# A change to a kernel

A Trainium2 kernel in raw Bass. Each change is traced through the code before it is run; then its result is given, and at the end why.

## The inputs

From the reference program:

~~~python
D_MODEL = 1024
BATCH = 1
SEQ = 256
DEPTH = 2
HEAD_DIM = 64
N_HEADS = D_MODEL // HEAD_DIM
SB_HEADS = N_HEADS // 4
DIL_HEADS = N_HEADS - SB_HEADS
DIL_PATTERNS = ((128, 1), (512, 4), (2048, 16))
DIL_GROUP_HEADS = DIL_HEADS // len(DIL_PATTERNS)
OUT_WIDTH = (SB_HEADS + DIL_GROUP_HEADS) * HEAD_DIM
BLOCK = 128
N_BUCKETS = 32
MAX_DISTANCE = 2048
D_FF = 2816
RWKV_HEAD = 64
RWKV_HEADS = D_MODEL // RWKV_HEAD
D_DECAY_LORA = 64
D_AAA_LORA = 64
D_GATE_LORA = 160
NORM_EPS = 1e-6
GN_EPS = 64e-5
NEG_INF = -1e30
N_EVEN = (DEPTH + 1) // 2
N_ODD = DEPTH // 2
D_PLE = 256
D_POOL = 512
D_CONV = D_MODEL - D_POOL
POOL_WINDOWS = (2, 4, 8, 16)
N_POOL_GROUPS = len(POOL_WINDOWS)
POOL_GROUP_DIM = D_POOL // N_POOL_GROUPS
CONV_WIDTH = 31
D_IN_PROJ = D_POOL + 2 * D_CONV
D_FF_DENSE = 2816
N_EXPERTS = 8
TOP_K = 2
D_FF_EXPERT = 3584
N_DENSE = (DEPTH + 1) // 2
N_MOE = DEPTH // 2
DEEPNORM_ALPHA = (2.0 * DEPTH) ** 0.25
DEEPNORM_BETA = (8.0 * DEPTH) ** -0.25
def setup_inputs(seed=0):
    out = dict(first_inputs(seed))
    for name, value in second_inputs(seed + 1).items():
        if name != "x":
            out[name + "_2"] = value
    return out
def setup_inputs(seed=0):
    import zlib
    import numpy as np
    out = dict(_drawn_inputs(seed))
    spreads = {}
    factors = {'attn_q_norm': 7.901,
     'attn_k_norm': 7.716,
     'rw_w1': 8.0,
     'rw_w2': 8.0,
     'rw_a2': 2.903,
     'rw_kk': 80.579,
     'rw_lnx_b': 8.0,
     'pool_scale_2': 23.347,
     'conv_b_2': 6.582,
     'conv_ln_g_2': 27.573,
     'conv_ln_b_2': 29.994}
    for name, (base, spread) in spreads.items():
        noise = np.random.default_rng([zlib.crc32(name.encode()), seed]).standard_normal(out[name].shape)
        drawn = base * np.exp(spread * noise) if base else spread * noise
        out[name] = __import__('jax').numpy.asarray(drawn.astype(out[name].dtype))
    for name, factor in factors.items():
        out[name] = (out[name] * factor).astype(out[name].dtype)
    return out
~~~

## The kernel

This version passes the check below. Parts that the changes do not touch are left out, as marked.

~~~python
from contextlib import ExitStack
import numpy as np
import concourse.bass as bass
from concourse import mybir
F32 = mybir.dt.float32
F32R = mybir.dt.float32r
ALU = mybir.AluOpType
ACT = mybir.ActivationFunctionType
AX_X = mybir.AxisListType.X
P = 128
D = 1024
T = 256
KT = D // P
TT = T // P
# ... lines 15 to 19 left out
HEAD = 64
# ... lines 21 to 23 left out
N_GROUPS = len(DIL_PATTERNS)
# ... lines 25 to 29 left out
RW_CHUNK = 64
# ... lines 31 to 36 left out
ALPHA = 4.0 ** 0.25
ARENA = 23296
RAW_SLOTS = 3
MORE_SLOTS = 2
MORE_RAW_AT = 9 * KT * T
AFTER_MIXES = {("rw_wo", 3): ("rw_wv", 3, 4), ("ffn_w_gate", 33): ("rw_wk", 3, 7), ("ffn_w_up", 33): ("rw_wr", 3, 8)}
# ... lines 43 to 49 stand in the diff
    ("attn_q_norm", 1), ("attn_k_norm", 1), ("pool_scale_2", 8), ("conv_w_2", 2 * CONV_WIDTH * 4),
    ("conv_b_2", 8), ("conv_ln_g_2", 8), ("conv_ln_b_2", 8), ("ln1_g_2", 16), ("ln1_b_2", 16),
    ("ln2_g_2", 16), ("ln2_b_2", 16), ("router_w_2", KT * N_EXPERTS),
]
PARAM_AT = {}
N_PARAM = 0
# ... lines 56 to 67 left out
N_LOGIT = P + 2 * P
def constant_arrays():
    row, col = np.arange(P)[:, None], np.arange(P)[None, :]
    c = np.zeros((P, N_CONST), np.float32)
    def put(name, value):
        at = CONST_AT[name]
# ... lines 74 to 84 left out
    put("restart", (np.arange(T)[None, :] % RW_CHUNK) != 0)
    before = (row < col).astype(np.float32)
    stick = np.concatenate([before, np.ones((P, P), np.float32), before], axis=1)
    dil = []
    for tile in range(TT):
        keys = np.arange(P * (tile + 1))[None, :]
        dist = tile * P + row - keys
        for window, r in DIL_PATTERNS:
            ok = (dist >= 0) & (dist <= window) & (dist % r == 0)
# ... lines 94 to 104 stand in the diff
    pick = np.zeros((N_EXPERTS, N_EXPERTS, P), np.float32)
    pick[np.arange(N_EXPERTS), np.arange(N_EXPERTS), :] = 1.0
    return {"consts": c, "stick_mask": stick, "dilated_mask": dil, "rwkv_masks": rw,
            "moe_tables": np.concatenate([(row < col).astype(np.float32), np.broadcast_to(col, (P, P)).astype(np.float32)],
                                         axis=1),
            "inverse_count": np.ascontiguousarray(count), "expert_rows": pick.reshape(N_EXPERTS, -1)}
def bucket_of_distance():
    d = np.arange(T)
    large = 16 + (np.log(np.maximum(d, 1) / 16.0) / np.log(MAX_DISTANCE / 16.0) * 16).astype(np.int64)
# ... lines 114 to 116 left out
    def several(name, first, n, split=True):
# ... lines 118 to 159 left out
    def step(self, name):
        self.count += 1
        if self.counted:
            assert self.value[name] == self.count, (name, self.value[name], self.count)
        else:
            assert name not in self.value, name
            self.value[name] = self.count
        return self.semaphore, 1
    def at(self, name):
        return self.semaphore, self.value[name] if self.counted else 1
# ... lines 170 to 183 left out
class Kernel:
    def __init__(self, nc, ctx, dram, out):
# ... lines 186 to 191 left out
        def track(name):
            self.tracks.append(Track(sem(name)))
# ... lines 194 to 205 left out
        hidden_hi, self.hidden_scratch = sb_rounded("hidden_hi", 4 * T)
        self.hidden = hidden_hi, sb("hidden_lo", 4 * T, F32R)
        self.x = sb("x_T", KT * T)
        at = nc.sbuf_base
        self.xn = sb("normed_T", KT * T)
        other_hi = nc.alloc_sbuf_tensor_at("other_source_hi", [P, KT * T], F32R, offset=at)
        at = nc.sbuf_base
        self.sq = sb("squares", KT * T)
        self.other_source = other_hi, nc.alloc_sbuf_tensor_at("other_source_lo", [P, KT * T], F32R, offset=at)
        self.arena_at = nc.sbuf_base
        self.arena = sb("arena", ARENA)
# ... lines 217 to 223 left out
        self.bank = [ctx.enter_context(nc.psum_tensor(f"bank{i}", [P, 512], F32)) for i in range(8)]
# ... lines 225 to 244 left out
        self.pair_mm = [track(f"pair{i}_products_done") for i in range(PAIRS)]
        self.pair_act = [track(f"pair{i}_scalar_done") for i in range(PAIRS)]
        self.pair_dve = [track(f"pair{i}_vector_done") for i in range(PAIRS)]
        self.pair_pool = [track(f"pair{i}_gpsimd_done") for i in range(PAIRS)]
# ... lines 249 to 272 left out
        first = min(n for n, (name, _, _) in enumerate(self.stream) if name.startswith("exp_"))
        self.first_wide = first
        turn = [RAW_SLOTS + i for i in range(MORE_SLOTS)] + [(first - len(AFTER_MIXES) + i) % RAW_SLOTS for i in range(RAW_SLOTS)]
        self.slot, self.landing, self.before = [], [], []
# ... lines 277 to 297 left out
    def col(self, name, i=0):
        return self.param[:, PARAM_AT[name] + i:PARAM_AT[name] + i + 1]
    def con(self, name):
        at = CONST_AT[name]
# ... lines 302 to 307 left out
        at = slice((j % HALVES) * HALF, (j % HALVES + 1) * HALF)
        return self.w_hi[:, at], self.w_lo[:, at]
    def taken(self, name, i, part=1):
# ... lines 311 to 314 left out
    n, part = k.halves[j]
    return k.raw_slots[k.slot[n]][:, part * HALF:(part + 1) * HALF]
def ahead(k, name, i, part, done, most=HALVES):
    n = k.unit[name, i]
    if part is None:
        before = [j for j, (m, _) in enumerate(k.halves) if m < n]
# ... lines 321 to 326 left out
def split_hi(k, name, i, part=None, most=HALVES):
    for j in ahead(k, name, i, part, k.hi_done, most):
# ... lines 329 to 334 left out
        k.act.copy(k.weights(j)[0], raw_half(k, j)).then_inc(k.w_hi_ready, 1)
        k.hi_done = j + 1
def split_lo(k, name, i, part=None, most=HALVES):
# ... lines 338 to 345 left out
def mm(k, dst, lhsT, rhs, start, stop, shared=False):
    return k.pe.matmul(dst, lhsT, rhs, start=start, stop=stop, skip_group_check=shared)
def mm3(k, dst, w, at, src, src_at, start, stop, shared, moving_weights=False):
    for i, (a, b) in enumerate(((0, 0), (0, 1), (1, 0))):
        lhsT, rhs = (src[b][:, src_at], w[a][:, at]) if moving_weights else (w[a][:, at], src[b][:, src_at])
        ins = mm(k, dst, lhsT, rhs, start and i == 0, stop and i == 2, shared)
    return ins
def source_hi(k, fill, i, piece, width=T, src_hi=None):
    src_hi = src_hi or k.src_hi
    k.act.copy(blk(k.source[0], i, width), piece).then_inc(*src_hi.step((fill, i)))
def source_lo(k, fill, i, piece, width=T, src_hi=None, src=None):
# ... lines 357 to 362 left out
def squares_scalar(k, f, z, n_k, ready):
    for i in range(n_k):
        ready(i)
        k.act.activation(blk(k.sq, i), blk(z, i), ACT.Square).then_inc(*k.norm_roots.step((f, "square", i)))
# ... lines 367 to 369 left out
        ins = mm(k, k.bank[bank][:, 0:T], k.con("ones"), blk(k.sq, i), i == 0, i == n_k - 1)
# ... lines 371 to 387 left out
        ins = mm(k, k.bank[bank][:, 0:T], k.con("ones"), blk(z, i), i == 0, i == n_k - 1)
# ... lines 389 to 449 left out
def ffn_tensor(k, f, tr, names, first, n, late=False):
    gate_name, up_name, down_name = names
    for i in range(n):
        banks = unit_banks(k, i)
        for part, name in ((0, gate_name), (1, up_name)):
# ... lines 455 to 471 left out
        if late and i == 0:
            k.pe.wait_ge(k.consts_landed, 16)
            k.pe.wait_ge(*k.square_sum.at((f, 1)))
            mm(k, k.bank[7][:, 0:T], k.con("ones"), blk(k.sq, 0), True, True).then_inc(*k.norm_sums.step((f, "square")))
# ... lines 476 to 492 left out
def ffn_scalar(k, f, tr, names, first, n, late=False):
    gate_name, up_name, down_name = names
    def silus(i):
        for b in range(2):
            piece = blk(k.act_buf, 2 * (i % 2) + b)
            k.act.wait_ge(*tr.hidden.at((f, i, b, "gate" if late else "gate_sum")))
            k.act.activation(piece, piece, ACT.Silu).then_inc(*tr.gates.step((f, i, b, "silu")))
    def low(i, b, tile, part):
        bank = unit_banks(k, i)[b][part]
        k.act.copy(blk(tile, 2 * (i % 2) + b), bank[:, T:2 * T]).then_inc(*tr.gates.step((f, i, b, ("gate", "up")[part])))
# ... lines 503 to 527 left out
def ffn_vector(k, f, tr, names, first, n, late=False):
# ... lines 529 to 533 left out
    def total(i, b, tile, part, name):
        piece = blk(tile, 2 * (i % 2) + b)
# ... lines 536 to 538 left out
    for i in range(n):
# ... lines 540 to 556 left out
        for b in range(2):
            j = 2 * (i % 2) + b
            piece = blk(k.act_buf, j)
# ... lines 560 to 588 left out
EXPERT_UNITS = D_FF_EXPERT // CHUNK
# ... lines 590 to 633 left out
def project_tensor(k, name, i, bank, fill=None, tokens_first=False, between=None):
# ... lines 635 to 665 left out
        at = 3 * A
# ... lines 667 to 676 left out
        self.slot = [self.work[:, 8 * T + i * cols:8 * T + (i + 1) * cols] for i in range(4)]
# ... lines 678 to 736 left out
    for tt in range(TT):
# ... lines 738 to 747 left out
    at = slice((MERGED_AT + 2 * u + s) * T, (MERGED_AT + 2 * u + s + 1) * T)
    for c in blocks:
        ins = mm3(k, k.bank[OUT_BANKS[c // 2]][:, (c % 2) * T:(c % 2 + 1) * T], k.weights(j), slice(c * P, (c + 1) * P),
                  k.source, at, u == 0 and s == 0 and c % 2 == 0, u == 1 and s == 1, True)
# ... lines 752 to 756 left out
    bank = k.bank[SUMS_BANK]
    k.pe.wait_ge(*k.square_sum.at(("attn", 1)))
    mm(k, bank[:, 0:T], k.con("ones"), blk(k.sq, 0), True, True)
    for tt in range(TT):
        ins = mm(k, bank[:, T + tt:T + tt + 1], k.sq[:, tt * P:(tt + 1) * P], k.con("ones")[:, 0:1], True, True)
    ins.then_inc(*k.norm_sums.step(("attn", "square")))
def stick_scores_tensor(k, a, h):
    rows, block, bank = slice(HEAD * (h % 2), HEAD * (h % 2) + HEAD), h // 2, k.bank[h]
# ... lines 765 to 771 left out
    bank, plus, between = k.bank[h], a.slot[h][:, N_LOGIT:2 * N_LOGIT], a.slot[h][:, 2 * N_LOGIT:3 * N_LOGIT]
# ... lines 773 to 779 left out
    rows, bank, wt = slice(HEAD * (h % 2), HEAD * (h % 2) + HEAD), k.bank[h], a.slot[h][:, 3 * N_LOGIT:4 * N_LOGIT]
# ... lines 781 to 790 left out
    for tt in (1, 0):
# ... lines 792 to 802 left out
def dilated_turn_tensor(k, a, j):
    for tt in (1, 0):
        n, lw = N_GROUPS * (tt + 1), a.task(j, tt)[:, 0:N_GROUPS * T]
        k.pe.wait_ge(*k.at_dve.at(("share", j, tt)))
        for p in range(n):
            ins = k.pe.transpose(task_banks(k, j, tt)[p // 4][:, p % 4 * P:(p % 4 + 1) * P], lw[:, p * P:(p + 1) * P],
                                 k.con("ident"))
            if p in (3, n - 1):
                ins.then_inc(*k.at_mm.step(("turned", j, tt, p // 4)))
def dilated_values_tensor(k, a, j):
    rows = slice(HEAD * (j % 2), HEAD * (j % 2) + HEAD)
    for tt in (1, 0):
        n, pt = N_GROUPS * (tt + 1), a.task(j, tt)[:, N_GROUPS * T:2 * N_GROUPS * T]
        k.pe.wait_ge(*k.at_act.at(("turned", j, tt, (n - 1) // 4)))
# ... lines 817 to 848 left out
        bank = k.bank[unit_bank(i)]
# ... lines 850 to 898 left out
        for tt in (1, 0):
# ... lines 900 to 908 left out
def dilated_exp_scalar(k, a, j):
    for tt in (1, 0):
        width, w4 = N_GROUPS * P * (tt + 1), a.task(j, tt)
        small = w4[:, 2 * N_GROUPS * T:2 * N_GROUPS * T + 4]
        k.act.wait_ge(*k.at_dve.at(("least", j, tt)))
        k.act.activation(w4[:, 0:width], w4[:, 0:width], ACT.Exp, bias=small[:, 1:2], scale=1.0,
                         accum_out=small[:, 2:3]).then_inc(*k.at_act.step(("exp", j, tt)))
def dilated_turn_scalar(k, a, j):
    for tt in (1, 0):
        n, pt = N_GROUPS * (tt + 1), a.task(j, tt)[:, N_GROUPS * T:2 * N_GROUPS * T]
        for p0 in range(0, n, 4):
            m = min(4, n - p0)
            k.act.wait_ge(*k.at_mm.at(("turned", j, tt, p0 // 4)))
            k.act.copy(pt[:, p0 * P:(p0 + m) * P], task_banks(k, j, tt)[p0 // 4][:, 0:m * P])\
                .then_inc(*k.at_act.step(("turned", j, tt, p0 // 4)))
def attention_vector(k):
# ... lines 925 to 985 left out
    for c in range(KT):
# ... lines 987 to 991 left out
        k.dve.scalar_tensor_tensor(blk(k.x, c), k.bank[OUT_BANKS[c // 2]][:, (c % 2) * T:(c % 2 + 1) * T], 1.0, blk(k.x, c),
                                   ALU.mult, ALU.add).then_inc(*k.x_added.step(("attn", c)))
def dilated_logits_vector(k, a, j):
    for tt in (1, 0):
# ... lines 996 to 998 left out
        small = w4[:, 2 * N_GROUPS * T:2 * N_GROUPS * T + 4]
# ... lines 1000 to 1007 left out
        k.dve.tensor_reduce(small[:, 0:1], w4[:, 0:width], AX_X, ALU.max).then_inc(*k.at_dve.step(("most", j, tt)))
        k.dve.wait_ge(*k.at_dve.at(("most", j, tt)))
        k.dve.tensor_scalar(small[:, 1:2], small[:, 0:1], -1.0, None, ALU.mult).then_inc(*k.at_dve.step(("least", j, tt)))
def dilated_share_vector(k, a, j):
    for tt in (1, 0):
        width, w4 = N_GROUPS * P * (tt + 1), a.task(j, tt)
        small = w4[:, 2 * N_GROUPS * T:2 * N_GROUPS * T + 4]
        k.dve.wait_ge(*k.at_act.at(("exp", j, tt)))
        k.dve.reciprocal(small[:, 3:4], small[:, 2:3]).then_inc(*k.at_dve.step(("inverse", j, tt)))
# ... lines 1017 to 1019 left out
def attention_gpsimd(k):
# ... lines 1021 to 1025 left out
    for i in range(GROUP_HEADS * N_GROUPS):
        piece, masked = (blk(tile, n, N_LOGIT) for tile, n in ((a.bias, i), (a.dmask, i % N_GROUPS)))
        k.pool.wait_ge(k.w_read, 20 + 3 * i)
        ins = k.pool.tensor_tensor(piece, piece, masked, ALU.add)
# ... lines 1030 to 1032 left out
    for u in range(3, 9):
# ... lines 1034 to 1036 left out
        k.pool.tensor_tensor(square, square, least, ALU.add).then_inc(*k.at_pool.step(("squares", u)))
class RwkvTiles:
    def __init__(self, k):
        A = KT * T
        self.ld, self.r, self.kx, self.a = (k.arena[:, i * A:(i + 1) * A] for i in range(4))
        self.g = k.arena[:, 5 * A:6 * A]
        self.xx = self.bonus = k.arena[:, 6 * A:7 * A]
        self.VN = k.arena[:, 10 * A:11 * A]
        self.xm = {MIX_W: self.VN, MIX_A: self.g, MIX_K: k.arena[:, 7 * A:8 * A], MIX_G: self.VN,
                   MIX_R: k.arena[:, 8 * A:9 * A], MIX_V: k.arena[:, 4 * A:5 * A]}
        at = 9 * A
        self.lora = k.arena[:, at:at + 4 * T]
        at += 4 * T
        self.WC = k.arena[:, at:at + KT * T // RW_CHUNK]
        at += KT * T // RW_CHUNK
# ... lines 1052 to 1058 stand in the diff
        self.homes = [(w[:, 0:A], w[:, A:2 * A]) for w in (k.w_hi_scratch[:, :], k.w_lo_scratch[:, :])]
        self.ar = k.arena[:, 0:2 * A].rearrange("p (w x) -> p w x", w=2)
MIX_R, MIX_W, MIX_K, MIX_V, MIX_A, MIX_G = range(6)
PAIRS = 2
UNITS = KT // PAIRS
ROUNDS = 26
# ... lines 1065 to 1078 left out
        earlier = RW_USES[n - 4]
# ... lines 1080 to 1092 left out
def rwkv_project_tensor(k, t, use, name, u, which):
    w = k.raw_unit(name, u)
    k.pe.wait_ge(*k.landed(k.unit[name, u]))
    bank = claim_bank(k, (use, u))
    for j in range(2):
        for kt in range(KT):
# ... lines 1099 to 1107 left out
    bank = claim_bank(k, ("norm", u))
    for i in range(2 * TT):
        ins = mm(k, bank[:, 2 * i:2 * i + 2], t.kk2[:, i * P:(i + 1) * P], k.con("head_ones")[:, 0:P:HEAD], True, True)
# ... lines 1111 to 1113 left out
    bank = claim_bank(k, ("inv", u))
    for i in range(2 * TT):
        ins = mm(k, bank[:, i * P:(i + 1) * P], t.tmp[:, i * P:(i + 1) * P], k.con("ident"), True, True)
# ... lines 1117 to 1119 left out
    bank = claim_bank(k, ("bonus", u))
    for j in range(2):
        ins = mm(k, bank[:, j * T:(j + 1) * T], k.con("head_ones"), blk(t.tmp, j), True, True)
    ins.then_inc(*k.rw_mm.step(("bonus", u)))
def turn_values_tensor(k, t, u):
    bank = claim_bank(k, ("turn", u))
# ... lines 1126 to 1136 left out
        bank = claim_bank(k, ("gate", c // 2))
# ... lines 1138 to 1149 left out
    for kt in blocks:
# ... lines 1151 to 1157 left out
def dense_tensor(k, t, p):
    u = p + 1
    if u < UNITS:
        keys = rwkv_project_tensor(k, t, "K", "rw_wk", u, MIX_K)
# ... lines 1162 to 1181 left out
def rwkv_tensor(k):
# ... lines 1183 to 1188 left out
        for kt in range(KT):
# ... lines 1190 to 1216 left out
    for p in range(UNITS):
        pairs = [pair_tensor(k, t, PAIRS * p + i, i) for i in range(PAIRS)]
        dense = dense_tensor(k, t, p)
# ... lines 1220 to 1228 left out
def values_scalar(k, t, u):
# ... lines 1230 to 1232 left out
    k.act.copy(t.v[u % 2], use_bank(k, ("V", u))[:, :]).then_inc(*k.rw_act.step(("V", u)))
def turned_scalar(k, t, u):
    k.act.wait_ge(*k.rw_mm.at(("turn", u)))
    k.act.copy(unit_of(t.VN, u), use_bank(k, ("turn", u))[:, :]).then_inc(*k.rw_act.step(("turn", u)))
def keys_scalar(k, t, u):
    k.act.wait_ge(*k.raw_taken.at(("rw_wk", u)))
    k.act.copy(unit_of(t.kx, u), use_bank(k, ("K", u))[:, :]).then_inc(*k.rw_act.step(("K", u)))
# ... lines 1240 to 1245 left out
def rate_scalar(k, t, u):
    k.act.wait_ge(*k.raw_taken.at(("rw_wr", u)))
    k.act.copy(unit_of(t.r, u), use_bank(k, ("R", u))[:, :]).then_inc(*k.rw_act.step(("R", u)))
def gate_scalar(k, t, c):
    k.act.wait_ge(*(k.raw_taken.at(("gate_out", 0)) if c == 3 else k.rw_mm.at(("gate", c))))
    k.act.copy(unit_of(t.g, c), use_bank(k, ("gate", c))[:, :]).then_inc(*k.rw_act.step(("gate", c)))
def rwkv_scalar(k):
# ... lines 1253 to 1255 left out
    k.act.dma_start(t.masks, k.dram["rwkv_masks"]).then_inc(k.rw_masks_landed, 16)
# ... lines 1257 to 1309 left out
        ins = dve.tensor_scalar(blk(t.kk, j), blk(t.kx, 2 * u + j), k.col("rw_kk", 2 * u + j), None, ALU.mult)
    ins.then_inc(*ve.step(("kk", u)))
def key_rate_vector(k, t, u):
    dve, ve = k.dve, k.rw_pre_dve
    for j in range(2):
        ins = dve.tensor_scalar(blk(t.tmp, j), blk(t.a, 2 * u + j), -1.0, k.col("rw_ka", 2 * u + j), ALU.add, ALU.mult)
    ins.then_inc(*ve.step(("ka", u)))
    dve.wait_ge(*ve.at(("ka", u)))
    dve.scalar_tensor_tensor(unit_of(t.kx, u), t.tmp, 1.0, unit_of(t.kx, u), ALU.add, ALU.mult).then_inc(*ve.step(("k", u)))
# ... lines 1319 to 1348 left out
        ins = dve.scalar_tensor_tensor(blk(t.tmp, j), blk(t.r, c), k.col("rw_rk", c), blk(t.kx, c), ALU.mult, ALU.mult)
# ... lines 1350 to 1363 left out
def rwkv_vector(k):
# ... lines 1365 to 1373 left out
    def mixed(which):
        for kt in range(KT):
            dve.scalar_tensor_tensor(blk(t.xm[which], kt), blk(t.xx, kt), k.col("rw_mix", which * KT + kt),
                                     blk(k.xn, kt), ALU.mult, ALU.add).then_inc(*k.rw_dve.step((which, kt)))
# ... lines 1378 to 1396 left out
    for step in (key_inverse_vector, key_scaled_vector, decayed_vector, rate_key_vector, rate_grown_vector, key_shrunk_vector):
# ... lines 1398 to 1416 left out
def rwkv_gpsimd(k):
# ... lines 1418 to 1421 left out
    k.pool.memset(k.hidden_scratch[:, :], 0.0).then_inc(*k.rw_zeroed.step("zeros"))
    k.pool.wait_ge(k.rw_masks_landed, 16)
    for kt in range(0, KT, PAIRS):
# ... lines 1425 to 1429 left out
N_MAT = 2 * TT
C = RW_CHUNK
QUADRANTS = ((0, 0), (1, 1), (0, 1), (1, 0))
def half_columns(z, size, which):
    return z.rearrange("p (q w b) -> p q w b", w=2, b=size)[:, :, which, :]
def dense(z, size):
    return z.rearrange("p (q b) -> p q b", b=size)
def part(i):
    return slice(i * HEAD, (i + 1) * HEAD)
class PairTiles:
    def __init__(self, k, t, kt, slot):
        first, second = t.homes[slot]
        self.sc_cols = first[:, 0:4 * N_MAT * C]
        self.sc = self.sc_cols.rearrange("p (m i w t) -> p m i w t", i=2, m=N_MAT, w=2)
# ... lines 1444 to 1467 stand in the diff
    z = PairTiles(k, t, kt, slot)
    pe, p, a, d, g = k.pe, k.pair_mm[slot], k.pair_act[slot], k.pair_dve[slot], k.pair_pool[slot]
    b0, b1 = z.b
    head_ones, ident = k.con("head_ones"), k.con("ident")
    if kt >= PAIRS:
        pe.wait_ge(*a.at((kt - PAIRS, "std")))
    pe.wait_ge(*k.rw_pre_dve.at(("ops", kt // PAIRS)))
    for s in range(TT):
        for i, src in enumerate((z.bt, z.kt_)):
            for h, c in QUADRANTS:
                at = (2 * s + i) * P
                mm(k, z.b[h][part(c), at:at + P].rearrange("p (w t) -> p w t", w=2), src[part(h), chunk_columns(s, c)],
# ... lines 1480 to 1512 stand in the diff
            pe.wait_ge(*g.at((kt, dst)))
            for s in range(TT):
                ins = pe.transpose(b1[:, s * P:(s + 1) * P], src[:, s * P:(s + 1) * P], ident)
            ins.then_inc(*p.step((kt, dst)))
        yield
        pe.wait_ge(*a.at((kt, "X", li)))
        if li == 0:
            pe.wait_ge(*d.at((kt, "TiT")))
# ... lines 1521 to 1533 stand in the diff
        s, c = divmod(n, 2)
# ... lines 1535 to 1549 stand in the diff
            for i in range(4):
                for h in range(2):
                    ins = mm(k, b0[part(h), i * C:(i + 1) * C], z.S[i][part(h), :],
                             z.ar[part(h), 1, chunk_columns(i // 2, i % 2)], True, True)
            ins.then_inc(*p.step((kt, "y_states")))
        yield
        pe.wait_ge(*a.at((kt, "U", n)))
        if n < 3:
            for h in range(2):
                m = 2 * s + h
                mm(k, b0[part(h), 0:HEAD], mat(z.KH, c, m), mat(z.VN, c, m), True, False)
                ins = mm(k, b0[part(h), 0:HEAD], mat(z.BH, c, m), mat(z.U, c, m), False, True)
            ins.then_inc(*p.step((kt, "S", n + 1)))
            yield
    pe.wait_ge(*a.at((kt, "y")))
    for s in range(TT):
        for c, h in QUADRANTS:
            m = 2 * s + h
            mm(k, z.b[c][part(h), s * C:(s + 1) * C], mat(z.U, c, m), z.MrbT[part(c), 2 * h + s, :], True, False)
            ins = mm(k, z.b[c][part(h), s * C:(s + 1) * C], mat(z.VN, c, m), z.MrkT[part(c), 2 * h + s, :], False, True)
# ... lines 1570 to 1572 left out
    mm(k, b0[:, 0:T], head_ones, z.y, True, True).then_inc(*p.step((kt, "sum")))
    yield
    pe.wait_ge(*a.at((kt, "y2")))
    mm(k, b0[:, 0:T], head_ones, z.y2, True, True).then_inc(*p.step((kt, "sum2")))
    yield
def pair_scalar(k, t, kt, slot):
    z = PairTiles(k, t, kt, slot)
# ... lines 1580 to 1591 stand in the diff
            act.copy(dst, b1[:, 0:T]).then_inc(*a.step((kt, name)))
        yield
        yield
    for n in range(4):
        s, c = divmod(n, 2)
        if n > 0:
            yield
        act.wait_ge(*p.at((kt, "U", n)))
        act.copy(z.U[part(c), s * P:(s + 1) * P], b1[part(c), 0:P]).then_inc(*a.step((kt, "U", n)))
        yield
        if n == 0:
            act.wait_ge(*p.at((kt, "S", 1)))
            act.copy(z.S[1], b0[:, 0:HEAD]).then_inc(*a.step((kt, "S", 1)))
        if n == 3:
            act.wait_ge(*p.at((kt, "y_states")))
            act.copy(z.y, b0[:, 0:T]).then_inc(*a.step((kt, "y")))
# ... lines 1608 to 1613 left out
    act.activation(z.y2, b0[:, 0:T], ACT.Sqrt, bias=k.con("eps_gn"), scale=1.0 / HEAD).then_inc(*a.step((kt, "std")))
    yield
def pair_vector(k, t, kt, slot):
    z = PairTiles(k, t, kt, slot)
    dve, p, a, d, g = k.dve, k.pair_mm[slot], k.pair_act[slot], k.pair_dve[slot], k.pair_pool[slot]
    b0, b1 = z.b
    def chained(ins, name):
        ins.then_inc(*d.step((kt, name)))
        dve.wait_ge(*d.at((kt, name)))
    for h in range(2):
# ... lines 1624 to 1640 stand in the diff
        last = li == len(LEVELS) - 1
        if earlier is not None:
            next(earlier, None)
        yield
        dve.wait_ge(*p.at((kt, "t", li)))
# ... lines 1646 to 1656 stand in the diff
        s, c = divmod(n, 2)
        if n > 0:
            if n == 1:
# ... lines 1660 to 1667 stand in the diff
        if n in (1, 2):
            dve.wait_ge(*p.at((kt, "S", n + 1)))
            dve.wait_ge(*(a.at((kt, "S", 1)) if n == 1 else d.at((kt, "S", n))))
            dve.scalar_tensor_tensor(z.S[n + 1], z.S[n], z.WC[:, n:n + 1], b0[:, 0:HEAD], ALU.mult, ALU.add)\
                .then_inc(*d.step((kt, "S", n + 1)))
# ... lines 1673 to 1675 left out
    for c in range(2):
        piece = z.y.rearrange("p (s c t) -> p s c t", s=TT, c=2)[:, :, c, :]
        ins = dve.tensor_tensor(piece, z.b[c][:, 0:P].rearrange("p (s t) -> p s t", s=TT), piece, ALU.add)
# ... lines 1679 to 1685 left out
def finish_vector(k, t, kt, slot):
# ... lines 1687 to 1692 left out
    dve.scalar_tensor_tensor(z.y, z.y, k.col("rw_lnx_g", kt), z.y2, ALU.mult, ALU.mult).then_inc(*d.step((kt, "y_scaled")))
# ... lines 1694 to 1696 left out
    dve.scalar_tensor_tensor(z.y, z.y, k.col("rw_lnx_b", kt), blk(t.bonus, kt), ALU.add, ALU.add)\
        .then_inc(*d.step((kt, "y_bonus")))
    yield
    dve.wait_ge(*d.at((kt, "y_bonus")))
    dve.wait_ge(*k.rw_act.at(("gate", 3)))
# ... lines 1702 to 1726 stand in the diff
    at = ARENA - 4 * TE_TAPS * P
    return k.arena[:, at + i * P:at + (i + 1) * P]
def taps_gpsimd(k, layer):
    for i in range(4 * TE_TAPS):
        g, j = i // TE_TAPS, i % TE_TAPS
        ins = k.pool.tensor_scalar(tap_matrix(k, i), k.con("ident"), k.col("conv_w_2", (layer * CONV_WIDTH + j) * 4 + g),
# ... lines 1733 to 1736 left out
        at = 0
# ... lines 1738 to 1777 left out
        ins = mm(k, k.bank[g][:, 0:T], w[:, g * P:(g + 1) * P], t.dd[:, g, :], True, True)
# ... lines 1779 to 1809 left out
    j, kt = k.half["w_out_2", 4 * layer + v, s], 2 * v + s
# ... lines 1811 to 1813 left out
        ins = mm3(k, k.bank[c // 2][:, (c % 2) * T:(c % 2 + 1) * T], k.weights(j), slice(c * P, (c + 1) * P),
                  k.source, slice(kt * T, (kt + 1) * T), kt == 0 and c % 2 == 0, kt == KT - 1, True)
# ... lines 1816 to 1818 left out
def mixer_scalar(k, layer):
# ... lines 1820 to 1826 left out
        bank, two = k.bank[4 + q % 4], slice(2 * (u % 2) * T, 2 * (u % 2) * T + 2 * T)
# ... lines 1828 to 1848 left out
    for g in range(4):
# ... lines 1850 to 1853 left out
        k.act.copy(blk(k.source[0], 4 + g), blk(t.y, g)).then_inc(*k.src_hi.step((f, g)))
# ... lines 1855 to 1857 left out
    for u in range(2):
        k.act.copy(blk(k.source[0], 2 + u, 2 * T), k.bank[6 + u][:, :]).then_inc(*k.src_hi.step((("point", layer), u)))
# ... lines 1860 to 1883 left out
def mixer_vector(k, layer):
# ... lines 1885 to 1931 left out
    for c in range(KT):
        if c % 2 == 0:
            k.dve.wait_ge(*(k.mix_mm.at((layer, "out", c // 2)) if c < KT - 2 else k.taken("w_out_2", 4 * layer + 3)))
        k.dve.scalar_tensor_tensor(blk(t.z, c), blk(k.x, c), ALPHA, k.bank[c // 2][:, (c % 2) * T:(c % 2 + 1) * T],
                                   ALU.mult, ALU.add).then_inc(*k.mix_dve.step((layer, "z", c)))
# ... lines 1937 to 1968 left out
        ins = k.pool.tensor_tensor(t.dd[:, i, :], t.sums[i][:, i, PAD_POOL:UP], t.inv[:, i, :], ALU.mult)
# ... lines 1970 to 1987 left out
def per_layer_scalar(k, layer, ready):
# ... lines 1989 to 1992 left out
    for i in range(2):
        k.act.copy(blk(k.hidden[0], i), blk(pT, i)).then_inc(*k.src_hi.step((("p", layer), i)))
# ... lines 1995 to 2024 left out
E = N_EXPERTS
class MoeTiles:
    def __init__(self, k):
        A = KT * T
        small = k.arena[:, 4096:4096 + 2 * 64]
        self.logits, self.order, self.first, self.second = (small[:, i * TT * E:(i + 1) * TT * E] for i in range(4))
# ... lines 2031 to 2034 left out
        self.earlier, self.ramp = k.arena[:, 6 * A:6 * A + P], k.arena[:, 6 * A + P:6 * A + 2 * P]
        self.rows = k.arena[0:E, 0:E * P]
        self.gT, self.wide = k.arena[0:E, 1024:1024 + T], k.arena[:, 1280:1280 + E * T]
# ... lines 2038 to 2048 left out
def route_tensor(k):
    t = MoeTiles(k)
    at = PARAM_AT["router_w_2"]
    for kt in range(KT):
        k.pe.wait_ge(*k.x_normed.at((("ln1", 1), kt)))
        ins = mm(k, k.bank[4][0:E, 0:T], k.param[:, at + kt * E:at + (kt + 1) * E], blk(k.x, kt), kt == 0, kt == KT - 1)
# ... lines 2055 to 2057 left out
    for tt in range(TT):
        ins = mm(k, k.bank[5][:, tt * E:(tt + 1) * E], t.gT[:, tt * P:(tt + 1) * P], k.con("ident")[0:E, 0:E], True, True)
    ins.then_inc(*k.route_mm.step("turned"))
    own_x_tensor(k, 1)
    own_x_tensor(k, 2)
    first, second = t.chosen[:, 0:E], t.chosen[:, E:2 * E]
# ... lines 2064 to 2070 left out
    mm(k, bank[:, 2 * E:3 * E], ones, second, False, True).then_inc(*k.route_mm.step("places"))
    own_x_tensor(k, 3)
def route_scalar(k):
# ... lines 2074 to 2076 left out
    k.act.dma_start(k.arena[:, 6 * A:6 * A + 2 * P], k.dram["moe_tables"]).then_inc(k.moe_landed, 16)
# ... lines 2078 to 2084 left out
def route_vector(k, tile_limit):
# ... lines 2086 to 2094 left out
    k.dve.wait_ge(*k.route_mm.at("turned"))
# ... lines 2096 to 2104 left out
    k.dve.tensor_tensor(t.chosen, t.first, t.second, ALU.add).then_inc(*k.route_dve.step("chosen"))
# ... lines 2106 to 2192 left out
def all_scalar(k):
# ... lines 2194 to 2203 left out
    for i in range(n):
        for u in (2 * i, 2 * i + 1):
            split_both(split_hi, k, EXPERT_IN, u)
        for b in range(2):
            j = 2 * (i % 2) + b
            piece = blk(k.act_buf, j)
# ... lines 2210 to 2220 left out
def all_vector(k):
# ... lines 2222 to 2227 left out
    for i in range(n):
        for u in (2 * i, 2 * i + 1):
            split_both(split_lo, k, EXPERT_IN, u)
        for b in range(2):
            j = 2 * (i % 2) + b
            piece, bank = blk(k.act_buf, j), k.bank[4 + j]
# ... lines 2234 to 2277 left out
def own_gather_tensor(k, t, p, banks):
    mt, sc, ve = k.own_mm, k.own_act, k.own_dve
# ... lines 2280 to 2310 left out
def own_gather_scalar(k, t, p, spare):
    mt, sc = k.own_mm, k.own_act
# ... lines 2313 to 2344 left out
def own_tensor(k):
    t = MoeTiles(k)
    mt, sc, ve = k.own_mm, k.own_act, k.own_dve
# ... lines 2348 to 2397 left out
    last = E * EXPERT_UNITS - 1
# ... lines 2399 to 2415 left out
def own_scalar(k):
    t = MoeTiles(k)
    mt, sc, ve = k.own_mm, k.own_act, k.own_dve
# ... lines 2419 to 2437 left out
    last = E * EXPERT_UNITS - 1
# ... lines 2439 to 2456 left out
def own_vector(k):
    t = MoeTiles(k)
    mt, sc, ve = k.own_mm, k.own_act, k.own_dve
# ... lines 2460 to 2474 left out
    def scatter(e, spare):
        for u in range(4):
            spare += 1
            piece = t.z[:, 2 * u * T:(2 * u + 2) * T]
# ... lines 2479 to 2483 left out
    last = E * EXPERT_UNITS - 1
    for n in range(last + 1):
# ... lines 2486 to 2492 left out
        piece = blk(k.act_buf, n % 2)
# ... lines 2494 to 2693 left out
~~~

## The check

Each version is built for the chip and then run in the instruction-level simulator with its race detector on. The run must end, and the outputs must be finite and agree with the reference within bounds. A version can fail by a data race, a semaphore race, a deadlock, NaN or inf, wrong values, a read of memory that it has not written, or a refusal by the build. The simulator fills memory that was never written with NaN and refuses most reads of bytes that still belong to an earlier tile. The race detector takes semaphore waits and drains, with what follows from them, as order. Queue order serves between TensorE's matmuls and transposes, except in the row-tile case below; on another engine it does not order a compute instruction's write after an earlier compute instruction's read, whatever the distance. It also counts as data races, when nothing orders them, two engines on one PSUM bank and 32-partition quadrant, reads included; two matmuls from different row tiles of one tiling mode into one bank and quadrant; and two Pool instructions in which different Q7 cores both read or both write the same 16 partitions, the cores being counted from each operand's start partition. A wait on an engine's compute instruction covers its earlier compute instructions. Most reads of SBUF or PSUM bytes last written under another tensor's name are refused, padding included.

## Change 1, to the kernel above

~~~diff
--- before.py
+++ after.py
@@ -43,7 +43,9 @@
 HALVES = 4
 HALF = UNIT // 2
 LEVELS = (2, 4, 8, 16, 32)
-N_RW_MASK = 10
+BLOCK = 32
+N_SMALL_MASK = 7
+RW_MASKS = 2 * RW_CHUNK + N_SMALL_MASK * BLOCK
 PARAMS = [
     ("ffn_norm", 4 * KT), ("mix_norm", 2 * KT), ("rw_mix", 6 * KT), ("rw_w0", KT), ("rw_a0", KT),
     ("rw_kk", KT), ("rw_ka", KT), ("rw_rk", KT), ("rw_lnx_g", KT), ("rw_lnx_b", KT),
@@ -94,11 +96,13 @@
             dil.append(np.where(ok, 0.0, NEG_INF).astype(np.float32))
     dil = np.concatenate(dil, axis=1)
     row6, col6 = row[0:RW_CHUNK], col[:, 0:RW_CHUNK]
-    rw = [row6 < col6, row6 <= col6]
-    for b in (1,) + LEVELS:
-        rw.append((row6 // (2 * b) == col6 // (2 * b)) & (row6 % (2 * b) < b) & (col6 % (2 * b) >= b))
-    rw += [rw[2].T, row6 == col6]
-    rw = np.tile(np.concatenate(rw, axis=1).astype(np.float32), (2, 1))
+    wide = np.tile(np.concatenate([row6 < col6, row6 <= col6], axis=1).astype(np.float32), (P // RW_CHUNK, 1))
+    row3, col3 = row[0:BLOCK], col[:, 0:BLOCK]
+    small = []
+    for b in (1,) + LEVELS[:-1]:
+        small.append((row3 // (2 * b) == col3 // (2 * b)) & (row3 % (2 * b) < b) & (col3 % (2 * b) >= b))
+    small += [small[0].T, row3 == col3]
+    rw = np.concatenate([wide, np.tile(np.concatenate(small, axis=1).astype(np.float32), (P // BLOCK, 1))], axis=1)
     t = np.arange(T)
     count = np.stack([1.0 / np.minimum(t + 1.0, w) for w in POOL_WINDOWS]).astype(np.float32)
     count = np.broadcast_to(count.reshape(1, -1), (P, 4 * T))
@@ -1052,7 +1056,7 @@
         self.states = k.arena[:, at:at + PAIRS * 4 * HEAD]
         at += PAIRS * 4 * HEAD
         self.root, self.inverse = k.arena[:, at:at + 8], k.arena[:, at + 8:at + 16]
-        self.masks = k.arena[:, ARENA - N_RW_MASK * RW_CHUNK:ARENA]
+        self.masks = k.arena[:, ARENA - RW_MASKS:ARENA]
         self.tmp, self.kk, self.kk2 = (k.xn[:, 2 * i * T:2 * (i + 1) * T] for i in range(3))
         self.grow, self.cum = k.source_scratch[0][:, :], k.source_scratch[1][:, :]
         self.v = [k.act_buf[:, 2 * i * T:2 * (i + 1) * T] for i in range(2)]
@@ -1444,24 +1448,37 @@
         self.MabT, self.MrbT = self.sc[:, :, 0, 0, :], self.sc[:, :, 0, 1, :]
         self.MakT, self.MrkT = self.sc[:, :, 1, 0, :], self.sc[:, :, 1, 1, :]
         at = 4 * N_MAT * C
-        self.Ti, self.TiT, self.U = (first[:, at + i * N_MAT * C:at + (i + 1) * N_MAT * C] for i in range(3))
-        self.lev = [second[:, i * N_MAT * C:(i + 1) * N_MAT * C] for i in range(2)]
+        self.Ti, self.TiT, self.M, self.X32 = (first[:, at + i * N_MAT * BLOCK:at + (i + 1) * N_MAT * BLOCK] for i in range(4))
+        at += 4 * N_MAT * BLOCK
+        self.U = first[:, at:at + N_MAT * C]
+        self.lev = [second[:, i * N_MAT * BLOCK:(i + 1) * N_MAT * BLOCK] for i in range(2)]
         self.KH, self.BH, self.Xs, self.y, self.y2 = (second[:, (2 + i) * T:(3 + i) * T] for i in range(5))
         self.VN = blk(t.VN, kt)
-        self.X = [k.sq[:, (slot * 4 + i) * N_MAT * C:(slot * 4 + i + 1) * N_MAT * C] for i in range(4)]
-        self.X.append(k.hidden_scratch[:, slot * N_MAT * C:(slot + 1) * N_MAT * C])
+        self.X = [k.sq[:, (slot * 4 + i) * N_MAT * BLOCK:(slot * 4 + i + 1) * N_MAT * BLOCK] for i in range(4)]
+        self.full = k.hidden_scratch[:, slot * N_MAT * C:(slot + 1) * N_MAT * C]
         self.S = [t.states[:, (slot * 4 + i) * HEAD:(slot * 4 + i + 1) * HEAD] for i in range(4)]
         self.b = k.bank[2 * slot], k.bank[2 * slot + 1]
         self.bt, self.kt_ = blk(t.a, kt), blk(t.kx, kt)
         self.WC = t.WC[:, kt * 4:(kt + 1) * 4]
         self.ar = t.ar[:, :, kt * T:(kt + 1) * T]
         self.masks, self.kt = t.masks, kt
-    def mask(self, i, n=1):
-        return self.masks[:, i * C:(i + n) * C].rearrange("p (o t) -> p o t", o=1).to_broadcast([P, N_MAT, n * C])
+    def wide_mask(self):
+        return self.masks[:, 0:2 * C].rearrange("p (o t) -> p o t", o=1).to_broadcast([P, N_MAT, 2 * C])
+    def mask(self, i, n=N_MAT):
+        at = 2 * C + i * BLOCK
+        return self.masks[:, at:at + BLOCK].rearrange("p (o t) -> p o t", o=1).to_broadcast([P, n, BLOCK])
 def chunk_columns(s, c):
     return slice(s * P + c * C, s * P + (c + 1) * C)
 def mat(z, c, m):
     return z[part(c), m * C:(m + 1) * C]
+def rows32(c, b):
+    return slice((2 * c + b) * BLOCK, (2 * c + b + 1) * BLOCK)
+def tile32(z, c, b, m):
+    return z[rows32(c, b), m * BLOCK:(m + 1) * BLOCK]
+def half_tile(bank, c, b, m, size):
+    return dense(bank[rows32(c, b), m * BLOCK // 2:(m + 1) * BLOCK // 2], size)
+def block_columns(s, c, b):
+    return slice(s * P + c * C + b * BLOCK, s * P + c * C + (b + 1) * BLOCK)
 def mats(z):
     return z.rearrange("p (m t) -> p m t", m=N_MAT)
 def pair_tensor(k, t, kt, slot):
@@ -1480,33 +1497,38 @@
                    z.ar[part(h), :, chunk_columns(s, c)], True, True)\
                     .then_inc(*p.step((kt, "sc", s, i, h, c)))
     yield
-    for s in range(TT):
-        for h, c in QUADRANTS:
-            if s == 0 and c == h:
-                pe.wait_ge(*d.at((kt, "sc", h)))
-            mm(k, mat(z.b[h], c, s), z.ar[part(h), 0, chunk_columns(s, c)], z.bt[part(h), chunk_columns(s, c)],
-               True, True)
-    for s in range(TT):
-        for h, c in QUADRANTS:
-            ins = mm(k, mat(z.b[h], 1 - c, 2 + s), z.bt[part(h), chunk_columns(s, c)],
-                     z.ar[part(h), 0, chunk_columns(s, c)], True, True)
+    for turned in range(2):
+        for s in range(TT):
+            for b in range(2):
+                for h, c in QUADRANTS:
+                    if turned == 0 and s == 0 and b == 0 and c == h:
+                        pe.wait_ge(*d.at((kt, "sc", h)))
+                    keys, rates = z.bt[part(h), block_columns(s, c, b)], z.ar[part(h), 0, block_columns(s, c, b)]
+                    lhsT, rhs = (keys, rates) if turned else (rates, keys)
+                    ins = mm(k, tile32(z.b[h], c, b, 2 * turned + s), lhsT, rhs, True, True)
     ins.then_inc(*p.step((kt, "ab")))
     yield
     for li, size in enumerate(LEVELS):
         last = li == len(LEVELS) - 1
         pe.wait_ge(*d.at((kt, "t", li - 1)))
-        pe.wait_ge(*g.at((kt, "level", li)))
-        lev, X = z.lev[li % 2], z.X[li]
-        for m in range(N_MAT):
-            for c in range(2):
-                ins = mm(k, dense(b0[part(1 - c), m * C // 2:(m + 1) * C // 2], size), mat(lev, c, m),
-                         half_columns(mat(z.Ti, c, m), size, 0), True, True)
+        if last:
+            for m in range(N_MAT):
+                for c in range(2):
+                    ins = mm(k, tile32(b0, c, 1, m), z.MabT[rows32(c, 0), m, BLOCK:C], tile32(z.Ti, c, 0, m), True, True)
+        else:
+            pe.wait_ge(*g.at((kt, "level", li)))
+            lev, X = z.lev[li % 2], z.X[li]
+            for m in range(N_MAT):
+                for c in range(2):
+                    for b in range(2):
+                        ins = mm(k, half_tile(b0, c, b, m, size), tile32(lev, c, b, m),
+                                 half_columns(tile32(z.Ti, c, b, m), size, 0), True, True)
         ins.then_inc(*p.step((kt, "x", li)))
         if li == 1:
             pe.wait_ge(*k.rw_act.at(("turn", kt // PAIRS)))
             for m in range(N_MAT):
                 for c in range(2):
-                    ins = mm(k, mat(b1, 1 - c, m), z.MakT[part(c), m // 2 + m % 2 * 2, :], mat(z.VN, c, m), True, True)
+                    ins = mm(k, mat(b1, c, m), z.MakT[part(c), m // 2 + m % 2 * 2, :], mat(z.VN, c, m), True, True)
             ins.then_inc(*p.step((kt, "Xs")))
         elif 1 < li < 4:
             dst, src = (("BH", z.bt), ("KH", z.kt_))[li - 2]
@@ -1521,13 +1543,18 @@
         elif li < 4:
             pe.wait_ge(*a.at((kt, ("Xs", "BH", "KH")[li - 1])))
         for m in range(N_MAT):
+            if last:
+                for c in range(2):
+                    ins = mm(k, tile32(b1, c, 0, m), tile32(z.X32, c, 1, m), tile32(z.TiT, c, 1, m), True, True)
+                continue
             for c in range(2):
-                ins = mm(k, dense(b1[part(c), m * C // 2:(m + 1) * C // 2], size), mat(X, c, m),
-                         half_columns(mat(z.TiT, c, m), size, 1), True, True)
-            if not last:
-                for c in range(2):
-                    ins = mm(k, dense(b0[part(1 - c), m * C // 2:(m + 1) * C // 2], size), mat(z.TiT, c, m),
-                             half_columns(mat(X, c, m), size, 0), True, True)
+                for b in range(2):
+                    ins = mm(k, half_tile(b1, c, b, m, size), tile32(X, c, b, m),
+                             half_columns(tile32(z.TiT, c, b, m), size, 1), True, True)
+            for c in range(2):
+                for b in range(2):
+                    ins = mm(k, half_tile(b0, c, b, m, size), tile32(z.TiT, c, b, m),
+                             half_columns(tile32(X, c, b, m), size, 0), True, True)
         ins.then_inc(*p.step((kt, "t", li)))
         yield
     for n in range(4):
@@ -1535,15 +1562,16 @@
         if n > 0:
             pe.wait_ge(*(a.at((kt, "S", 1)) if n == 1 else d.at((kt, "S", n))))
             for h in range(2):
-                ins = mm(k, z.b[h][part(1 - c), P:P + HEAD], z.ar[part(h), 0, chunk_columns(s, c)], z.S[n][part(h), :],
+                ins = mm(k, z.b[h][part(c), P:P + HEAD], z.ar[part(h), 0, chunk_columns(s, c)], z.S[n][part(h), :],
                          True, True)
             ins.then_inc(*p.step((kt, "keys", n)))
             yield
             pe.wait_ge(*d.at((kt, "Xs", n)))
         else:
             pe.wait_ge(*d.at((kt, "tt", len(LEVELS) - 1)))
+            pe.wait_ge(*g.at((kt, "full")))
         for h in range(2):
-            ins = mm(k, b1[part(c), h * HEAD:(h + 1) * HEAD], mat(z.TiT, 1 - c, 2 * h + s), mat(z.Xs, 1 - c, 2 * s + h),
+            ins = mm(k, b1[part(c), h * HEAD:(h + 1) * HEAD], mat(z.full, c, 2 * h + s), mat(z.Xs, c, 2 * s + h),
                      True, True)
         ins.then_inc(*p.step((kt, "U", n)))
         if n == 3:
@@ -1580,12 +1608,20 @@
     act, p, a, d = k.act, k.pair_mm[slot], k.pair_act[slot], k.pair_dve[slot]
     b0, b1 = z.b
     yield
+    act.wait_ge(*p.at((kt, "ab")))
+    for h in range(2):
+        ins = act.copy(z.M[:, 2 * h * BLOCK:2 * (h + 1) * BLOCK], z.b[h][:, 2 * BLOCK:4 * BLOCK])
+    ins.then_inc(*a.step((kt, "M")))
     yield
     if kt < PAIRS:
         act.wait_ge(*k.rw_zeroed.at("zeros"))
     for li, size in enumerate(LEVELS):
         act.wait_ge(*p.at((kt, "x", li)))
-        act.copy(half_columns(z.X[li], size, 0), dense(b0[:, 0:N_MAT * C // 2], size)).then_inc(*a.step((kt, "X", li)))
+        if li == len(LEVELS) - 1:
+            ins = act.copy(z.X32, b0[:, 0:N_MAT * BLOCK])
+        else:
+            ins = act.copy(half_columns(z.X[li], size, 0), dense(b0[:, 0:N_MAT * BLOCK // 2], size))
+        ins.then_inc(*a.step((kt, "X", li)))
         if 0 < li < 4:
             name, dst = (("Xs", z.Xs), ("BH", z.BH), ("KH", z.KH))[li - 1]
             act.wait_ge(*p.at((kt, name)))
@@ -1624,17 +1660,18 @@
         half = 2 * N_MAT * C
         dve.wait_ge(*p.at((kt, "sc", 1, 1, h, 1 - h)))
         dve.tensor_tensor(z.sc_cols[:, h * half:(h + 1) * half].rearrange("p (m x) -> p m x", m=N_MAT),
-                          z.b[h][:, :].rearrange("p (m x) -> p m x", m=N_MAT), z.mask(0, 2), ALU.mult)\
+                          z.b[h][:, :].rearrange("p (m x) -> p m x", m=N_MAT), z.wide_mask(), ALU.mult)\
             .then_inc(*d.step((kt, "sc", h)))
     yield
     dve.wait_ge(*p.at((kt, "ab")))
     for h in range(2):
-        for to, at, mask in ((z.Ti, 0, 8), (z.TiT, P, 2)):
-            dve.tensor_tensor(mats(to)[:, 2 * h:2 * h + 2, :], z.b[h][:, at:at + P].rearrange("p (m t) -> p m t", m=2),
-                              z.mask(mask)[:, 0:2, :], ALU.mult).then_inc(*d.step((kt, "T0", h, mask)))
-    dve.wait_ge(*d.at((kt, "T0", 1, 2)))
-    dve.tensor_tensor(mats(z.Ti), mats(z.Ti), z.mask(9), ALU.add).then_inc(*d.step((kt, "t", -1)))
-    dve.tensor_tensor(mats(z.TiT), mats(z.TiT), z.mask(9), ALU.add).then_inc(*d.step((kt, "TiT")))
+        for to, at, mask in ((z.Ti, 0, 5), (z.TiT, 2 * BLOCK, 0)):
+            dve.tensor_tensor(mats(to)[:, 2 * h:2 * h + 2, :],
+                              z.b[h][:, at:at + 2 * BLOCK].rearrange("p (m t) -> p m t", m=2),
+                              z.mask(mask, 2), ALU.mult).then_inc(*d.step((kt, "T0", h, mask)))
+    dve.wait_ge(*d.at((kt, "T0", 1, 0)))
+    dve.tensor_tensor(mats(z.Ti), mats(z.Ti), z.mask(6), ALU.add).then_inc(*d.step((kt, "t", -1)))
+    dve.tensor_tensor(mats(z.TiT), mats(z.TiT), z.mask(6), ALU.add).then_inc(*d.step((kt, "TiT")))
     yield
     earlier = finish_vector(k, t, kt - PAIRS, slot) if kt >= PAIRS else None
     for li, size in enumerate(LEVELS):
@@ -1646,11 +1683,17 @@
         dve.wait_ge(*(d.at((kt, "t", li - 1))))
         if li == 0:
             dve.wait_ge(*d.at((kt, "TiT")))
-        piece = half_columns(z.TiT, size, 1)
-        dve.tensor_tensor(piece, piece, dense(b1[:, 0:N_MAT * C // 2], size), ALU.add).then_inc(*d.step((kt, "tt", li)))
-        if not last:
+        if last:
+            for c in range(2):
+                ins = dve.tensor_copy(mats(z.full)[rows32(c, 0), :, BLOCK:C],
+                                      b1[rows32(c, 0), 0:N_MAT * BLOCK].rearrange("p (m t) -> p m t", m=N_MAT))
+            ins.then_inc(*d.step((kt, "tt", li)))
+        else:
+            piece = half_columns(z.TiT, size, 1)
+            dve.tensor_tensor(piece, piece, dense(b1[:, 0:N_MAT * BLOCK // 2], size), ALU.add)\
+                .then_inc(*d.step((kt, "tt", li)))
             piece = half_columns(z.Ti, size, 0)
-            dve.tensor_tensor(piece, piece, dense(b0[:, 0:N_MAT * C // 2], size), ALU.add)\
+            dve.tensor_tensor(piece, piece, dense(b0[:, 0:N_MAT * BLOCK // 2], size), ALU.add)\
                 .then_inc(*d.step((kt, "t", li)))
         yield
     for n in range(4):
@@ -1660,8 +1703,8 @@
                 dve.wait_ge(*a.at((kt, "Xs")))
             dve.wait_ge(*p.at((kt, "keys", n)))
             for h in range(2):
-                piece = mat(z.Xs, 1 - c, 2 * s + h)
-                ins = dve.tensor_tensor(piece, z.b[h][part(1 - c), P:P + HEAD], piece, ALU.add)
+                piece = mat(z.Xs, c, 2 * s + h)
+                ins = dve.tensor_tensor(piece, z.b[h][part(c), P:P + HEAD], piece, ALU.add)
             ins.then_inc(*d.step((kt, "Xs", n)))
             yield
         yield
@@ -1702,25 +1745,30 @@
     dve.tensor_tensor(blk(t.r, kt), z.y, blk(t.g, kt), ALU.mult).then_inc(*d.step((kt, "out")))
 def pair_gpsimd(k, t, kt, slot):
     z = PairTiles(k, t, kt, slot)
-    pool, p, d, g = k.pool, k.pair_mm[slot], k.pair_dve[slot], k.pair_pool[slot]
+    pool, p, a, d, g = k.pool, k.pair_mm[slot], k.pair_act[slot], k.pair_dve[slot], k.pair_pool[slot]
     def level(li):
-        pool.tensor_tensor(mats(z.lev[li % 2]), z.MabT, z.mask(3 + li), ALU.mult).then_inc(*g.step((kt, "level", li)))
+        pool.tensor_tensor(mats(z.lev[li % 2]), mats(z.M), z.mask(1 + li), ALU.mult).then_inc(*g.step((kt, "level", li)))
     def hat(src, name):
         src3 = src.rearrange("p (c t) -> p c t", t=C)
         wc = z.WC.rearrange("p (c o) -> p c o", o=1).to_broadcast([P, T // C, C])
         pool.tensor_tensor(src3, src3, wc, ALU.mult).then_inc(*g.step((kt, name)))
-    pool.wait_ge(*d.at((kt, "sc", 1)))
+    pool.wait_ge(*a.at((kt, "M")))
     level(0)
     yield
     level(1)
-    pool.wait_ge(*p.at((kt, "ab")))
     hat(z.bt, "BH")
     yield
     hat(z.kt_, "KH")
-    for li in range(len(LEVELS) - 2):
+    for li in range(len(LEVELS) - 3):
         pool.wait_ge(*p.at((kt, "x", li)))
         level(li + 2)
         yield
+    pool.wait_ge(*d.at((kt, "tt", len(LEVELS) - 2)))
+    for c in range(2):
+        for b in range(2):
+            ins = pool.tensor_copy(mats(z.full)[rows32(c, b), :, b * BLOCK:(b + 1) * BLOCK], mats(z.TiT)[rows32(c, b), :, :])
+    ins.then_inc(*g.step((kt, "full")))
+    yield
 TE_TAPS = 13
 VP, UP = T + PAD_CONV, T + PAD_POOL
 def tap_matrix(k, i):
~~~

### Trace

1. Hunks in order.
- Constants: `N_RW_MASK` becomes `BLOCK = 32`, `RW_MASKS` = 128 + 7·32 = 352 columns.
- `constant_arrays`: 128 wide mask columns, then seven 32-column masks: levels 1, 2, 4, 8, 16 (indices 0–4), transpose of 0 (5), identity (6).
- `t.masks`: the last 352 arena columns.
- `PairTiles`: `Ti`, `TiT`, `M`, `X32`, `lev`, `X` are 128 columns each; `full` takes 256 columns of `hidden_scratch`; 32-row helpers added.
- `pair_tensor` "ab" and "x": 32×32 matmuls into `z.b[h]` and `b0`; "Xs" goes to `mat(b1, c, m)`.
- `pair_tensor` "t": 32×32 matmuls into `b1`, `b0`.
- "keys" and "U": `1 - c` becomes `c`; new wait on `(kt, "full")`.
- `pair_scalar`: new copies of `z.b[h]` into `z.M`, step "M"; `X32` copy.
- `pair_vector`: mask indices, widths; last level copies `b1` into `full`.
- `pair_vector` "Xs": `1 - c` becomes `c`.
- `pair_gpsimd`: levels read `z.M` after "M"; the wait on "ab" is removed; four copies into `full`.

2. Shapes. `first` has A = 2048 columns: `sc_cols` 0:1024, four tiles 1024:1536, `U` 1536:1792. `second`: `lev` 0:256, `KH`…`y2` 512:1792. `X` for slot 1 ends at 8·128 = 1024 of `k.sq`. `full` for slot 1 ends at 512 of 1024. The host table is 128 + 224 = 352 wide, equal to `RW_MASKS`; the DRAM declaration of `rwkv_masks` is in lines left out. `z.mask(1 + li)` for li 0..3 gives levels 2, 4, 8, 16, and `z.mask(6)` is the identity. Everything printed fits.

3. "ab" matmuls. Operands sit at `part(h)` (64 rows, start 0 or 64); the output `tile32(z.b[h], c, b, 2*turned+s)` starts at partition 0, 32, 64 or 96. Row tile h writes only bank `z.b[h]`, so two row tiles never share a bank. Columns 0:64 hold the unturned products and 64:128 the turned ones. The waits on `("sc", h)` come at (h,c) = (0,0) and (1,1), before the first write to each bank, and cover VectorE's earlier read of that bank.

4. Readers after "ab". ScalarE, new:
`act.wait_ge(*p.at((kt, "ab")))`, then `act.copy(z.M[...], z.b[h][:, 2 * BLOCK:4 * BLOCK])` for h = 0, 1: columns 64:128, all 128 partitions.
VectorE: `dve.wait_ge(*p.at((kt, "ab")))`, then `tensor_tensor` reading `z.b[h][:, at:at + 2 * BLOCK]` with at = 0 and 64, all 128 partitions.
For kt = 0, slot 0, these are banks 0 and 1. Does anything order the two readers? ScalarE's only wait ahead of the copies is "ab". VectorE's waits up to "T0" are `("sc", 1, 1, h, 1 - h)` and "ab", both on TensorE's track. VectorE has no wait on `a.at((kt, "M"))`; ScalarE has none on "T0". Lines 1608–1626 of the new version print the whole path on both engines, and `yield` only interleaves the tracing. Both engines are released by one increment and read the same banks on all four quadrants. The Trainium skill, "PSUM — Partial Sum Buffer", states that a ScalarE read with a VectorE read on one bank and quadrant collides, even on disjoint columns, and the check counts it as a data race. This is present from kt = 0.

5. The next write to `b0`. Level 0 waits on `d.at((kt, "t", -1))` and `g.at((kt, "level", 0))`. The latter follows `pool.wait_ge(*a.at((kt, "M")))`, so ScalarE's reads precede the "x" matmuls. The removed Pool wait on "ab" is likewise implied by "M", so `hat(z.bt, "BH")` writes `z.bt` after TensorE's reads.

6. Levels 0–3 on TensorE. `tile32(lev, c, b, m)`, the moving operand and the output all use `rows32(c, b)`: row tile q writes quadrant q. Different row tiles share `b0` but never a quadrant. `half_tile` is 16 columns; m = 3 ends at column 64, matching the copy `b0[:, 0:N_MAT * BLOCK // 2]`. For size 16, `half_columns` of 32 columns gives q = 1, 16 columns. The odd halves of `X` need zeros; the printed memset covers `hidden_scratch` only, and lines 1424–1429 are left out.

7. Last level. The x matmuls read `z.MabT[rows32(c, 0), m, BLOCK:C]` (row tile 0 or 64) and write quadrants 1 and 3 of `b0`, columns 0:128. Row tile 0 writes quadrant 1 where row tile 32 wrote at "t" 3; the wait on `d.at((kt, "t", 3))` follows `p.at((kt, "t", 3))`, which orders them. `act.copy(z.X32, b0[:, 0:128])` also reads quadrants 0 and 2; columns 64:128 there were written by "ab" and 0:64 by the levels, so the bytes are written. The t matmuls (row tiles 32, 96) write quadrants 0 and 2 of `b1` after `a.at((kt, "X", 4))`; ScalarE's "KH" copy out of `b1` precedes "X" 4 on its queue and is covered by that wait.

8. `full`. Pool writes the diagonal blocks after "tt" 3; VectorE writes rows `rows32(c, 0)`, columns 32:64. The two regions are disjoint. Lower blocks keep the memset zeros. For kt ≥ 2 the previous "U" reads precede "std", which TensorE waits for, and the chain to "tt" 3 follows. The four Pool copies start at partitions 0, 32, 64, 96 and touch disjoint partitions; against the earlier full-width `level(3)`, the copy at partition 32 is counted as cores 0–1, but `level(3)` is complete by the chain "level" 3, "x" 3, "t" 3, "tt" 3. Both "U" waits have a matching step.

9. "Xs", "keys", "U". At li = 1, row tile c (64 rows) writes `part(c)` of `b1`: separate quadrants. "keys": row tile h into bank h, columns 128:192, read back by VectorE at the same `part(c)`. "U": `full`, `Xs` and the output are all at `part(c)`, and ScalarE copies `b1[part(c), 0:P]` to `z.U[part(c)]`. The indices agree.

10. Yields. Pool had 2 + 3 = 5; it now has 2 + 2 + 1 = 5. In slot order Pool waits on "tt" 3 of slot 0, then of slot 1; neither depends on the other's "full", as "full" is needed only at "U" 0. No cycle appears in the printed waits.

11. Weighing. The unordered ScalarE and VectorE reads of `z.b[0]` and `z.b[1]` in step 4 occur at the first pair, before any level, on every schedule, since no wait links them. A build refusal over 32-row tiles is not shown by any printed line: all start partitions are 0, 32, 64 or 96. The forecast is a PSUM bank conflict reported as a data race.

Verdict before the run: it fails with a data race (chance of passing: 4 in 100).

### Result

The version failed with a data race.

~~~text
PsumBankConflict: PSUM bank conflict (core 0): Activation READ(bank0) and the earlier DVE READ(bank0) both use PSUM bank 0, partitions 0-31, and nothing orders them: the earlier instruction is DVE instruction #863 and engine Activation is only synchronized with DVE instructions through #859.
Prior Instruction I-46673 : DVE TensorTensor out=[dt.float32@weights_hi_scratch_49_set+1152:[[4096, 128], [1, 64]]] in=[dt.float32@bank0_set+64:[[512, 128], [1, 64]], dt.float32@arena_set+23072:[[23296, 128], [0, 2], [1, 32]]] op=AluOpType.mult  update:S[pair0_vector_done]++1
Current Instruction I-37883 : ACT TensorCopy wait:S[pair0_products_done]>=17 out=[dt.float32@weights_hi_scratch_49_set+1280:[[4096, 128], [1, 64]]] in=[dt.float32@bank0_set+64:[[512, 128], [1, 64]]] 
  Fil
~~~

## Trying a fix

Step 4 already found this. Activation's `act.copy` into `z.M` (`weights_hi_scratch`+1280) and DVE #863, the `TiT` product with mask 0 (`arena`+23072), both read `bank0`+64. Activation waits only for `pair0_products_done` at 17, so it knows DVE through #859. The copies must follow `("T0", 1, 0)`, which also covers bank 1.

~~~diff
--- before.py
+++ after.py
@@ -1610,4 +1610,5 @@
     yield
     act.wait_ge(*p.at((kt, "ab")))
+    act.wait_ge(*d.at((kt, "T0", 1, 0)))
     for h in range(2):
         ins = act.copy(z.M[:, 2 * h * BLOCK:2 * (h + 1) * BLOCK], z.b[h][:, 2 * BLOCK:4 * BLOCK])
~~~

All four VectorE reads of the two banks precede both copies, for each pair and slot. VectorE reaches `("T0", 1, 0)` without waiting for "M", so the printed waits form no cycle; no step is added, so counts stay. TensorE still waits for "M" through `level(0)`. What remains is a hidden fault: the zeros in `X`, whose clearing is not fully printed, or Pool's copies into `full` that start at partitions 32 to 96. Passing is likely. Chance of passing: 82 in 100.

The patched version passed the check.

The added wait puts both copies after VectorE's four reads, and the run reports no conflict, though the patched version was not run on a chip. It is a cure and keeps the change whole. It gives up an overlap: the copy from bank 0 needs only `("T0", 0, 0)`, yet it waits for VectorE's reads of bank 1 too. By the printed waits, a VectorE wait on `(kt, "M")` before "T0" would order the readers too, but it was not run.

## Why change 1 failed

The rule that decides the case comes from the check and from the Trainium skill, "PSUM — Partial Sum Buffer": two engines on one bank and quadrant collide, reads included. In the kernel before the change, VectorE alone read these banks between "ab" and the "x" 0 matmuls.

A chip could go wrong too: that page reports error status 1004 and wrong data for overlapping ScalarE and VectorE reads, and one increment releases both here.

The trace in hindsight. Step 4 decided it, with the right pair of readers, bank and rule.

Step 4 is false in one claim: "Lines 1608–1626 of the new version print the whole path on both engines". That range holds only `pair_scalar`; the VectorE path is printed in the later `pair_vector` hunk. The finding stands. Step 6 misplaces a gap: line 1424, `for kt in range(0, KT, PAIRS):`, is printed, and the lines left out around the memset are 1418–1421 and 1425–1429.

Step 2 left the declaration of `rwkv_masks` open, and step 6 the zeros in `X`. Step 8 orders Pool's copies into `full` only after `level(3)` of their own slot; their order after the other slot's `level(3)` depends on how the left-out lines interleave the pairs. Step 11 argued the build's acceptance of 32-row tiles from start partitions alone. The failing version was built and ran, and the patched version passes with those lines untouched, which settles these doubts for the check only. The trace named no second fault, and the run showed none.

To carry over. When a change adds a read or write of a PSUM bank, list every access of that bank and quadrant by another engine, and find what orders each with the new one. Two readers released by one increment are not ordered with each other by that increment.
